# A change to a kernel

A Trainium2 kernel in Tile. Each change is traced through the code before it is run; then its result is given, and at the end why.

## The inputs

From the reference program:

~~~python
D_MODEL = 1024
BATCH = 1
SEQ = 512
DEPTH = 2
N_MIXERS = 2
N_CONV_LAYERS = (DEPTH + N_MIXERS - 1) // N_MIXERS
N_NSA_LAYERS = DEPTH // N_MIXERS
D_FF = 2816
CONV_WIDTH = 3
NSA_HEADS = 16
HEAD_DIM = D_MODEL // NSA_HEADS
NSA_GROUPS = 4
HEADS_PER_GROUP = NSA_HEADS // NSA_GROUPS
KV_DIM = NSA_GROUPS * HEAD_DIM
CMP_BLOCK = 32
CMP_STRIDE = 16
CMP_HIDDEN = 256
SEL_BLOCK = 64
SEL_TOP_N = 16
WINDOW = 512
Q_BLOCK = 128
REL_BUCKETS = 32
REL_MAX_DIST = 128
NSA_IN_DIM = NSA_HEADS * HEAD_DIM + 6 * KV_DIM + 3 * NSA_HEADS
RMS_EPS = 1e-6
NEG_INF = -1e30
FORCE = 1e9
HALF = 0.5
kernel_name = "hybrid_conv_nsa_macaron_adaln"
_drawn_inputs = setup_inputs
def setup_inputs(seed: int = 0) -> dict:
    key = jax.random.key(seed)
    ks = jax.random.split(key, 20)
    f32 = jnp.float32
    def nrm(k, shape, s):
        return jax.random.normal(k, shape, dtype=f32) * s
    return {
        "x": nrm(ks[0], (BATCH, SEQ, D_MODEL), 1.0),
        "c": nrm(ks[1], (BATCH, D_MODEL), 1.0),
        "norm_g": 1.0 + nrm(ks[2], (DEPTH, 3, D_MODEL), 0.02),
        "ada_w": nrm(ks[3], (DEPTH, D_MODEL, 9 * D_MODEL), 0.5 * D_MODEL ** -0.5),
        "ada_b": nrm(ks[4], (DEPTH, 9 * D_MODEL), 0.02),
        "ffn_w_in": nrm(ks[5], (DEPTH, 2, D_MODEL, 2 * D_FF), D_MODEL ** -0.5),
        "ffn_w_out": nrm(ks[6], (DEPTH, 2, D_FF, D_MODEL), D_FF ** -0.5),
        "conv_w_in": nrm(ks[7], (N_CONV_LAYERS, D_MODEL, 3 * D_MODEL), D_MODEL ** -0.5),
        "conv_w": nrm(ks[8], (N_CONV_LAYERS, CONV_WIDTH, D_MODEL), CONV_WIDTH ** -0.5),
        "conv_w_out": nrm(ks[9], (N_CONV_LAYERS, D_MODEL, D_MODEL), D_MODEL ** -0.5),
        "nsa_w_in": nrm(ks[10], (N_NSA_LAYERS, D_MODEL, NSA_IN_DIM), D_MODEL ** -0.5),
        "nsa_cmp_pos": nrm(ks[11], (N_NSA_LAYERS, CMP_BLOCK, HEAD_DIM), 0.5),
        "nsa_cmp_w1": nrm(ks[12], (N_NSA_LAYERS, 2, CMP_BLOCK * HEAD_DIM, CMP_HIDDEN), (CMP_BLOCK * HEAD_DIM) ** -0.5),
        "nsa_cmp_w2": nrm(ks[13], (N_NSA_LAYERS, 2, CMP_HIDDEN, HEAD_DIM), CMP_HIDDEN ** -0.5),
        "nsa_q_gain": 1.0 + nrm(ks[14], (N_NSA_LAYERS, HEAD_DIM), 0.02),
        "nsa_k_gain": 1.0 + nrm(ks[15], (N_NSA_LAYERS, 3, HEAD_DIM), 0.02),
        "nsa_w_out": nrm(ks[16], (N_NSA_LAYERS, D_MODEL, D_MODEL), D_MODEL ** -0.5),
        "rel_bias": nrm(ks[17], (REL_BUCKETS, NSA_HEADS), 0.5),
    }
def setup_inputs(seed=0):
    import zlib
    import numpy as np
    out = dict(_drawn_inputs(seed))
    spreads = {}
    factors = {'norm_g': 3.944,
     'nsa_q_gain': 62.695,
     'nsa_k_gain': 63.512,
     'rel_bias': 23.434,
     'nsa_cmp_pos': 7.433}
    for name, (base, spread) in spreads.items():
        noise = np.random.default_rng([zlib.crc32(name.encode()), seed]).standard_normal(out[name].shape)
        drawn = base * np.exp(spread * noise) if base else spread * noise
        out[name] = __import__('jax').numpy.asarray(drawn.astype(out[name].dtype))
    for name, factor in factors.items():
        out[name] = (out[name] * factor).astype(out[name].dtype)
    return out
~~~

## The kernel

This version passes the check below. Parts that the changes do not touch are left out, as marked.

~~~python
import math
from contextlib import ExitStack
import numpy as np
import concourse.bass as bass
import concourse.tile as tile
from concourse import mybir
from concourse.masks import make_identity
from concourse._compat import with_exitstack
F32 = mybir.dt.float32
F32R = mybir.dt.float32r
I32 = mybir.dt.int32
AF = mybir.ActivationFunctionType
ALU = mybir.AluOpType
AX = mybir.AxisListType
PSUM = bass.MemoryType.PSUM
DRAM = bass.MemoryType.DRAM
P = 128
D = 1024
T = 512
HT = T // 2
KD = D // P
FF = 2816
NJ = FF // P
PARTS = ((0, 8), (8, 15), (15, 22))
FOUR = ((0, 6), (6, 12), (12, 18), (18, 22))
NB = T // P
CW = 256
HD = 64
NHEAD = 16
NG = 4
NCMP = 31
NPAD = 32
TBL = 1024
NR = 16
EPS = 1e-6
MASK = 1e30
NSUB = 6
NMOD = 24
NADA = 24
FIRST = 3
GC0 = math.sqrt(2.0 / math.pi)
GC1 = 0.044715
RSQ = float(0x5F3759DF)
HALVES = ((0, HT), (HT, T))
@with_exitstack
def decoder_kernel(ctx, tc, xT, cT, ng, adaw, adab, ffi, ffo, cwi, cw, cwo,
                   nwi, nwg, pos, w1, w2, qg, kg, nwo, rb, onehot, rowok, out):
    nc = tc.nc
    def pool(es, name, bufs, **kw):
        kw.setdefault("reuse_waits", "tile")
        return es.enter_context(tc.tile_pool(name=name, bufs=bufs, **kw))
    cst = pool(ctx, "cst", 1)
    wp = pool(ctx, "wp", 4)
    tp = pool(ctx, "tp", 6)
    sp = pool(ctx, "sp", 3)
    dr = ctx.enter_context(tc.tile_pool(name="dr", bufs=1, space=DRAM))
    ps = None
    BANKS = {"mm": 6, "pr": 2, "nat": 2, "s": 2, "t": 2, "o": 2}
    def psum(name, tag="mm"):
        return ps.tile([P, T], F32, name=name, tag=tag, bufs=BANKS[tag])
    def new_psum():
        nonlocal ps
        ps_stack.pop_all().close()
        ps = pool(ps_stack, "ps", 1, space=PSUM)
    def tmp(name, n=T):
        return tp.tile([P, n], F32, name=name, tag="t", padded_shape=[P, T])
    ada_es = ctx.enter_context(ExitStack())
    ap = ada_es.enter_context(tc.tile_pool(name="ada", bufs=4))
    cond = ap.tile([P, D], F32, name="cond", bufs=1)
    nc.sync.dma_start(cond, bass.AP(tensor=cT.tensor, offset=cT.offset, ap=[[0, P], [1, D]]))
    x = [cst.tile([P, T], F32, name=f"x{d}") for d in range(KD)]
    ngs = cst.tile([P, NSUB * KD], F32, name="ngs")
    adabs = cst.tile([P, NSUB * NMOD], F32, name="adabs")
# ... lines 74 to 78 left out
    ident = cst.tile([P, P], F32, name="ident")
    make_identity(nc, ident)
    ones = cst.tile([P, P], F32, name="ones")
    nc.vector.memset(ones, 1.0)
    cws = cst.tile([P, 3 * KD], F32, name="cws")
    qgs = cst.tile([P, 1], F32, name="qgs")
    kgs = cst.tile([P, 3], F32, name="kgs")
    rowm = cst.tile([P, 1], F32, name="rowm")
    mods = cst.tile([P, NSUB * NMOD], F32, name="mods")
    nc.scalar.activation(cond, cond, AF.Silu)
    def mod(s, kind, d):
        c = s * NMOD + kind * KD + d
        return mods[:, c:c + 1]
    def ada_tile(ap, s, t, split=False):
        raw = ap.tile([P, D], F32, name="adaraw")
        nc.sync.dma_start(raw, adaw[s * NADA + t])
        m = mods[:, s * NMOD + t:s * NMOD + t + 1]
        if split:
            nc.gpsimd.tensor_tensor(raw, raw, cond, ALU.mult)
            nc.scalar.activation(raw, raw, AF.Copy, accum_out=m)
        else:
            nc.vector.tensor_tensor_reduce(out=raw, in0=raw, in1=cond, scale=1.0, scalar=0.0,
                                           op0=ALU.mult, op1=ALU.add, accum_out=m)
    def ada_scale(s, a, b):
        c = s * NMOD
        nc.vector.tensor_add(mods[:, c + a:c + b], mods[:, c + a:c + b], adabs[:, c + a:c + b])
        nc.vector.scalar_tensor_tensor(mods[:, c + a:c + b], mods[:, c + a:c + b], 1.0,
                                       ngs[:, s * KD + a:s * KD + b], op0=ALU.add, op1=ALU.mult)
    def ada_shift(s, a, b):
        c = s * NMOD + KD
        nc.vector.tensor_add(mods[:, c + a:c + b], mods[:, c + a:c + b], adabs[:, c + a:c + b])
    def ada_gate(s):
        c = s * NMOD + 2 * KD
        if s % 3 == 1:
            nc.vector.tensor_add(mods[:, c:c + KD], mods[:, c:c + KD], adabs[:, c:c + KD])
        else:
            nc.vector.tensor_add(mods[:, c:c + KD], mods[:, c:c + KD], adabs[:, c:c + KD])
            nc.vector.tensor_scalar(mods[:, c:c + KD], mods[:, c:c + KD], 0.5, None, op0=ALU.mult)
    def ada_first(ap, d):
        ada_tile(ap, 0, d)
        ada_tile(ap, 0, KD + d, d % 2 == 1)
        ada_scale(0, d, d + 1)
        ada_shift(0, d, d + 1)
    def ada_jobs(ap, s):
        lo = 2 * KD if s == 0 else 0
        jobs = [(lambda t=t: ada_tile(ap, s, t)) for t in range(lo, NADA)]
        def end():
            if s:
                ada_scale(s, 0, KD)
                ada_shift(s, 0, KD)
            ada_gate(s)
        return jobs + [end]
    def split(src, hi, lo):
        nc.scalar.activation(hi, src, AF.Copy)
        nc.vector.tensor_tensor(lo, src, hi, ALU.subtract)
    def mm3(o, sh, sl, mh, ml, first, last):
        nc.tensor.matmul(o, sh, mh, start=first, stop=False)
        nc.tensor.matmul(o, sh, ml, start=False, stop=False)
        nc.tensor.matmul(o, sl, mh, start=False, stop=last)
    def weights(src, nk, ncol, own=None):
        def part(name, dt, bufs):
            return (own or wp).tile([P, nk * ncol], dt, name=name, tag=name, padded_shape=[P, KD * P], bufs=bufs)
        hi, lo = part("whi", F32R, 3), part("wlo", F32R, 3)
        raw = part("wraw", F32, 3 if own is None else 2)
        nc.sync.dma_start(raw.rearrange("p (a n) -> p a n", a=src.shape[1]), src)
        split(raw, hi, lo)
        return [t.rearrange("p (k n) -> p k n", n=ncol) for t in (hi, lo)]
    def project(o, w, wc, h, ks, first, last, a=0, b=T):
        c = slice(wc * P, (wc + 1) * P)
        for n, (kw, k) in enumerate(ks):
            mm3(o, w[0][:, kw, c], w[1][:, kw, c], h[0][k][:, a:b], h[1][k][:, a:b],
                first and n == 0, last and n == len(ks) - 1)
    def rsqrt(v, n):
        def small(name, dt=F32):
            return sp.tile([P, n], dt, name=name, padded_shape=[P, 16], bufs=2)
# ... lines 154 to 165 left out
    class Norm:
        def __init__(self, s):
            self.s = s
            self.acc = tp.tile([P, T], F32, name="nacc", tag="nacc", bufs=1)
            self.n = [0, 0]
            self.pr = []
        def square(self, d, a, b, late):
            first = self.n[a // HT] == 0
            if first:
                nc.scalar.activation(self.acc[:, a:b], x[d][:, a:b], AF.Square)
            else:
                sq = tmp("sq", b - a)
                nc.scalar.activation(sq, x[d][:, a:b], AF.Square)
                eng = nc.vector if late else nc.gpsimd
                eng.tensor_tensor(self.acc[:, a:b], self.acc[:, a:b], sq, ALU.add)
            done = []
            for hf, (c0, c1) in enumerate(HALVES):
                if a <= c0 and c1 <= b:
                    self.n[hf] += 1
# ... lines 185 to 188 left out
        def finish(self, hfs):
            with tc.high_priority():
                n = 2 * len(hfs)
                self.pr += [psum("pr", "pr") for _ in hfs]
                pv = self.pr[hfs[0]]
                for t in range(n):
                    c = hfs[0] * HT + t * P
                    nc.tensor.matmul(pv[:, HT + t:HT + t + 1], self.acc[:, c:c + P], ones[:, 0:1], start=True, stop=True)
                v = sp.tile([P, n], F32, name="nv", tag="nv", padded_shape=[P, NB])
                nc.vector.tensor_scalar(v, pv[:, HT:HT + n], 1.0 / D, EPS, op0=ALU.mult, op1=ALU.add)
                r = rsqrt(v, n)
                for i, hf in enumerate(hfs):
                    dg = tmp("dg", HT).rearrange("p (a b) -> p a b", a=2)
                    for t in range(2):
                        nc.vector.tensor_scalar(dg[:, t, :], ident, r[:, 2 * i + t:2 * i + t + 1], None, op0=ALU.mult)
                    nc.tensor.matmul(self.pr[hf][:, 0:HT], ones, dg.rearrange("p a b -> p (a b)"), start=True, stop=True)
        def start(self):
            for d in range(KD):
                dst = self.acc if d == 0 else tmp("sq")
                nc.scalar.activation(dst, x[d], AF.Square)
                if d:
                    nc.vector.tensor_tensor(self.acc, self.acc, dst, ALU.add)
            self.all = psum("pr", "pr")
            pv = psum("pr", "pr")
            for t in range(NB):
                nc.tensor.matmul(pv[:, t:t + 1], self.acc[:, t * P:(t + 1) * P], ones[:, 0:1], start=True, stop=True)
            v = sp.tile([P, NB], F32, name="nv", tag="nv", padded_shape=[P, NB])
            nc.vector.tensor_scalar(v, pv[:, 0:NB], 1.0 / D, EPS, op0=ALU.mult, op1=ALU.add)
            r = rsqrt(v, NB)
            for hf in range(2):
                dg = tmp("dg", HT).rearrange("p (a b) -> p a b", a=2)
                for t in range(2):
                    nc.vector.tensor_scalar(dg[:, t, :], ident, r[:, 2 * hf + t:2 * hf + t + 1], None, op0=ALU.mult)
                nc.tensor.matmul(self.all[:, hf * HT:(hf + 1) * HT], ones, dg.rearrange("p a b -> p (a b)"),
                                 start=True, stop=True)
        def whole(self, d):
            sc, sh = mod(self.s, 0, d), mod(self.s, 1, d)
            xr = tmp("xr")
            nc.vector.tensor_mul(xr, x[d], self.all)
            nc.scalar.activation(self.hi[d], xr, AF.Identity, scale=sc, bias=sh)
            hf_ = tmp("hf")
            nc.scalar.activation(hf_, xr, AF.Identity, scale=sc, bias=sh)
            nc.vector.tensor_tensor(self.lo[d], hf_, self.hi[d], ALU.subtract)
        def alloc(self, hp):
            self.full = None
            self.hi = [hp.tile([P, T], F32R, name=f"hhi{d}") for d in range(KD)]
            self.lo = [hp.tile([P, T], F32R, name=f"hlo{d}") for d in range(KD)]
            return self.hi, self.lo
        def alloc_seven(self, tt, tq):
            self.full = tq.tile([P, KD, T], F32, name="hfull")
            self.t = [tq.tile([P, KD // 2, HT], F32, name=f"t{j}") for j in range(4)]
            self.th = [tt.tile([P, KD // 2, HT], F32R, name=f"th{j}") for j in range(4)]
            self.tl = [tt.tile([P, KD // 2, HT], F32R, name=f"tl{j}") for j in range(4)]
        def piece(self, d, hf):
            a, b = HALVES[hf]
            sc, sh = mod(self.s, 0, d), mod(self.s, 1, d)
            xr = tmp("xr", HT)
            nc.vector.tensor_mul(xr, x[d][:, a:b], self.pr[hf][:, 0:HT])
            hi = self.hi[d][:, a:b]
            nc.scalar.activation(hi, xr, AF.Identity, scale=sc, bias=sh)
            hf_ = tmp("hf", HT) if self.full is None else self.full[:, d, a:b]
            nc.vector.tensor_scalar(hf_, xr, sc, sh, op0=ALU.mult, op1=ALU.add)
            nc.vector.tensor_tensor(self.lo[d][:, a:b], hf_, hi, ALU.subtract)
        def quarters(self):
            n = KD // 2
            b11, b12 = self.full[:, 0:n, 0:HT], self.full[:, 0:n, HT:T]
            b21, b22 = self.full[:, n:KD, 0:HT], self.full[:, n:KD, HT:T]
            t = self.t
            nc.vector.tensor_tensor(t[0], b11, b12, ALU.subtract)
            nc.vector.tensor_tensor(t[2], b22, b12, ALU.subtract)
            nc.vector.scalar_tensor_tensor(t[1], t[0], -1.0, b22, op0=ALU.mult, op1=ALU.subtract)
            nc.vector.scalar_tensor_tensor(t[3], t[1], -1.0, b21, op0=ALU.mult, op1=ALU.subtract)
            for j in (2, 0, 3, 1):
                split(t[j], self.th[j], self.tl[j])
            self.blocks = [(lambda i, j=j: (self.th[j][:, i, :], self.tl[j][:, i, :])) for j in range(4)]
        def quarter(self, f, t):
            a, b = HALVES[t]
            return lambda i: (self.hi[f * KD // 2 + i][:, a:b], self.lo[f * KD // 2 + i][:, a:b])
    def residual(s, d, o, nrm, a=0, b=T, late=False):
        nc.vector.scalar_tensor_tensor(x[d][:, a:b], o[:, 0:b - a], mod(s, 2, d), x[d][:, a:b], op0=ALU.mult, op1=ALU.add)
        if nrm is not None:
            nrm.square(d, a, b, late)
        elif b == T:
            nc.sync.dma_start(out[d], x[d])
    def head_start(nrm, h, jobs):
        os = [psum("hs") for _ in jobs]
        def go(n, ks, a, b):
            for k in ks:
                w, wc, kw = jobs[n](k)
                project(os[n][:, a:b], w, wc, h, [(kw, k)], k == 0, k == KD - 1, a, b)
        for hf, (a, b) in enumerate(HALVES):
            for d in range(KD):
                nrm.piece(d, hf)
# ... lines 282 to 290 left out
        return os
    def tail(s, nrm, jobs, h, ahead):
        nxt = ahead() if ahead else None
        for a, b in HALVES:
            for d, w, wc, ks in jobs:
                o = psum("ty")
                project(o[:, 0:b - a], w, wc, h, ks, True, True, a, b)
                residual(s, d, o, nrm, a, b, True)
        return nxt
    def spread(jobs, n):
        left, total = [n], len(jobs)
        def fill():
            left[0] -= 1
            while len(jobs) * n > total * left[0]:
                jobs.pop(0)()
        return fill
    def ffn_in(f, j, c, own=None):
        return weights(ffi[f, j, c], KD, P, own)
    def ffn_out(f, d, m, j0, j1, own=None):
        src = ffo[f, d:d + m, :, j0 * P:j1 * P].rearrange("d p c -> p d c")
        return weights(src, m * (j1 - j0), P, own)
    class Hidden:
        def __init__(self, es, bufs):
            self.fa = pool(es, "fa", bufs, side="right")
            self.hi, self.lo = [], []
        def keep(self, af):
            hi = self.fa.tile([P, T], F32R, name="ahi", tag="a")
            lo = self.fa.tile([P, T], F32R, name="alo", tag="a")
            split(af, hi, lo)
            self.hi.append(hi)
            self.lo.append(lo)
        def activate(self, g, u):
            sg = tmp("sg")
            nc.scalar.activation(sg, g, AF.Silu)
            af = tmp("af")
            nc.vector.tensor_mul(af, sg, u)
            self.keep(af)
    def pair(f, j, h, own=None):
        gu = []
        for c in range(2):
            w = ffn_in(f, j, c, own if c else None)
            o = psum("gu")
            project(o, w, 0, h, [(k, k) for k in range(KD)], True, True)
            gu.append(o)
        return gu
    def ffn_first(s, f, nrm, nxt, extra, ahead, first, soon, own):
        with ExitStack() as es:
            hp = pool(es, "hp", 1)
# ... lines 339 to 343 left out
            def fill():
                early() if soon else late()
# ... lines 346 to 375 left out
    def ffn(s, f, nrm, nxt, w0, ahead):
        with ExitStack() as es:
# ... lines 378 to 385 left out
            def seven_products(j):
                QT = KD * P // 2
                quart = lambda c, k: ffi[f, j, c].rearrange("p k n -> p (k n)")[:, k * QT:(k + 1) * QT]
                raw = wp.tile([P, 2, QT], F32, name="wraw", tag="wraw", bufs=3)
                whi = wp.tile([P, 2, QT], F32R, name="whi", tag="whi", bufs=3)
                wlo = wp.tile([P, 2, QT], F32R, name="wlo", tag="wlo", bufs=3)
                qa = swa.tile([P, 2, QT], F32, name="qa", bufs=2)
                qb = swa.tile([P, 3, QT], F32, name="qb")
                ah_, al_ = (sw.tile([P, 2, QT], F32R, name=f"qa{e}", bufs=2) for e in "hl")
                bh_, bl_ = (sw.tile([P, 3, QT], F32R, name=f"qb{e}") for e in "hl")
                e = sw.tile([P, 4, HT], F32, name="e")
# ... lines 397 to 407 left out
                def product(o, w, b):
                    for i in range(KD // 2):
                        c = slice(i * P, (i + 1) * P)
                        mh, ml = b(i)
                        mm3(o, w[0][:, c], w[1][:, c], mh, ml, i == 0, i == KD // 2 - 1)
# ... lines 413 to 470 left out
    def conv(s, nrm, nxt, extra, w0, ahead, own):
        with ExitStack() as es:
# ... lines 473 to 479 left out
            for d in range(KD):
# ... lines 481 to 483 left out
                else:
                    os = []
                    for c in range(3):
                        w = weights(cwi[3 * d + c], KD, P, own if (d + c) % 2 else None)
                        o = psum("cv")
                        project(o, w, 0, h, ks, True, True)
                        os.append(o)
                    cg, v, b = os
                cs = tmp("cs")
                nc.scalar.activation(cs, cg, AF.Copy)
                u = ca.tile([P, T + 2], F32, name="u")
# ... lines 495 to 503 left out
                hi = ca.tile([P, T], F32R, name="zhi", bufs=KD)
                lo = ca.tile([P, T], F32R, name="zlo", bufs=KD)
# ... lines 506 to 510 left out
            h_es.close()
            tw = pool(es, "tw", 1)
            for d in range(KD - 3):
                w = weights(cwo[d], KD, P)
                o = psum("y")
                project(o, w, 0, z, ks, True, True)
                residual(s, d, o, nxt)
                fill()
            assert not extra
            return tail(s, nxt, [(d, weights(cwo[d], KD, P, tw), 0, ks) for d in range(KD - 3, KD)], z, ahead)
    tbl = dr.tile([2, P, TBL], F32, name="tbl")
    def bias_table():
        with tc.tile_pool(name="bt", bufs=1) as bt:
            oh = bt.tile([33, TBL], F32, name="oh")
            nc.sync.dma_start(oh, onehot)
            rbs = bt.tile([32, 16], F32, name="rbs")
            nc.sync.dma_start(rbs, rb)
            rbn = bt.tile([33, 16, NR], F32, name="rbn")
# ... lines 529 to 531 left out
            for A in range(2):
                ts = bt.tile([P, TBL], F32, name="ts")
                for c in range(2):
                    o = psum("pt")
                    nc.tensor.matmul(o, rbf[:, A * P:(A + 1) * P], oh[:, c * T:(c + 1) * T], start=True, stop=True)
                    nc.scalar.activation(ts[:, c * T:(c + 1) * T], o, AF.Copy)
                nc.sync.dma_start(tbl[A], ts)
    def nsa_in(c):
        return [weights(nwi[c, kh], KD // 2, CW) for kh in range(2)]
    def nsa(s, nrm, nxt, w0, ahead):
        with ExitStack() as es:
            na = pool(es, "na", 1, side="right")
            hpool = es.enter_context(ExitStack())
            hp = pool(hpool, "hp", 1)
            h = nrm.alloc(hp)
            kn = [[na.tile([P, 2, CW], F32, name=f"kn{b}{hf}") for hf in range(2)] for b in range(2)]
            vn = [[na.tile([P, NG, 2, HD], F32R, name=f"vn{b}{t}") for t in range(NB)] for b in range(2)]
            kch = na.tile([P, P], F32R, name="kch")
            kcl = na.tile([P, P], F32R, name="kcl")
            vcc = na.tile([P, 2, HD], F32R, name="vcc")
            gsb = na.tile([P, NB, 48], F32, name="gsb")
            qn = [None] * NG
            def natural(c, each):
                w = nsa_in(c)
                def half(hf):
                    o = psum("nat", "nat")
                    for t in range(2):
                        tk = slice((2 * hf + t) * P, (2 * hf + t + 1) * P)
                        oc = o[:, t * CW:(t + 1) * CW]
                        for k in range(KD):
                            wh, wl = w[k // 4]
                            mm3(oc, h[0][k][:, tk], h[1][k][:, tk], wh[:, k % 4, :], wl[:, k % 4, :],
                                k == 0, k == KD - 1)
                    each(hf, o)
                return [lambda: half(0), lambda: half(1)]
            def normed(dst):
                def each(hf, o):
                    sq = tmp("sq")
                    nc.scalar.activation(sq, o, AF.Square)
                    v = sp.tile([P, 8], F32, name="vq")
                    nc.vector.tensor_reduce(v, sq.rearrange("p (a b) -> p a b", b=HD), axis=AX.X, op=ALU.add)
                    nc.vector.tensor_scalar(v, v, 1.0 / HD, EPS, op0=ALU.mult, op1=ALU.add)
                    r = rsqrt(v, 8)
                    nc.vector.tensor_tensor(dst[hf].rearrange("p t (a b) -> p (t a) b", b=HD),
                                            o.rearrange("p (a b) -> p a b", b=HD),
                                            r[:, :, None].to_broadcast([P, 8, HD]), ALU.mult)
                return each
            def values(dst):
                def each(hf, o):
                    for t in range(2):
                        src = o[:, t * CW:(t + 1) * CW].rearrange("p (g e) -> p g e", e=HD)
                        d = dst[2 * hf + t]
                        split(src, d[:, :, 0, :], d[:, :, 1, :])
                return each
            def queries(g):
                qn[g] = [na.tile([P, 2, CW], F32, name=f"qn{g}{hf}", tag="qn", bufs=3) for hf in range(2)]
                return natural(g, normed(qn[g]))
            def query_steps(g):
                w = []
                for kh in range(2):
                    w.append(weights(nwi[g, kh], KD // 2, CW))
                    yield
                qn[g] = [na.tile([P, 2, CW], F32, name=f"qn{g}{hf}", tag="qn", bufs=3) for hf in range(2)]
                for hf in range(2):
                    o = psum("nat", "nat")
                    for t in range(2):
                        tk = slice((2 * hf + t) * P, (2 * hf + t + 1) * P)
                        oc = o[:, t * CW:(t + 1) * CW]
                        for k in range(KD):
                            wh, wl = w[k // 4]
                            mm3(oc, h[0][k][:, tk], h[1][k][:, tk], wh[:, k % 4, :], wl[:, k % 4, :],
                                k == 0, k == KD - 1)
                            if k % 4 == 3:
                                yield
                    normed(qn[g])(hf, o)
                yield
            def run(jobs):
                for j in jobs:
                    j()
            with ExitStack() as es2:
                compress, wv = compressor(es2, nrm, h, w0, kch, kcl, vcc, gsb)
                new_psum()
                run(queries(0))
                run(natural(8, normed(kn[0])))
                compress(0)
                run(natural(6, normed(kn[1])))
                run(natural(7, values(vn[1])))
                compress(1)
                run(natural(9, values(vn[0])))
                gates(es2, h, gsb)
            return attend(s, nxt, ahead, qn, kn, vn, kch, kcl, vcc, gsb, query_steps, hpool)
    def compressor(es, nrm, h, wk, kch, kcl, vcc, gsb):
            cm = pool(es, "cm", 1)
            wv = nsa_in(5)
            os = head_start(nrm, h, [(lambda k, w=w, A=A: (w[k // 4], A, k % 4)) for w in (wk, wv) for A in range(2)])
            poss = cm.tile([P, 16], F32, name="poss")
            nc.sync.dma_start(poss, pos)
            flh = cm.tile([P, 16, P], F32R, name="flh")
            fll = cm.tile([P, 16, P], F32R, name="fll")
            nc.gpsimd.memset(flh.bitcast(F32), 0.0)
            nc.gpsimd.memset(fll.bitcast(F32), 0.0)
            fhv = flh.rearrange("p i (g n) -> p i g n", g=NG)
            flv = fll.rearrange("p i (g n) -> p i g n", g=NG)
            t2s = []
            for kv in range(2):
                t2 = cm.tile([P, NG, T // 2], F32, name=f"t2{kv}")
# ... lines 638 to 644 left out
            def compress(kv):
                t2 = t2s[kv]
                for i in range(16):
                    src = t2[:, :, i:i + 8 * (NCMP - 1) + 1:8]
                    nc.scalar.activation(fhv[:, i, :, 0:NCMP], src, AF.Identity, bias=poss[:, i:i + 1])
                    nc.vector.scalar_tensor_tensor(flv[:, i, :, 0:NCMP], src, poss[:, i:i + 1], fhv[:, i, :, 0:NCMP],
                                                   op0=ALU.add, op1=ALU.subtract)
                ph = psum("ph", "nat")
                for c in range(4):
                    w = weights(w1[kv, c], KD // 2, CW)
                    for k in range(4):
                        i = c * 4 + k
                        mm3(ph[:, 0:CW], flh[:, i, :], fll[:, i, :], w[0][:, k, :], w[1][:, k, :], i == 0, i == 15)
                z = cm.tile([P, CW], F32, name="z")
                nc.vector.tensor_copy(z, ph[:, 0:CW])
                z3 = cm.tile([P, CW], F32, name="z3")
                nc.vector.tensor_mul(z3, z, z)
                nc.vector.tensor_scalar(z3, z3, GC1, 1.0, op0=ALU.mult, op1=ALU.add)
                nc.vector.tensor_mul(z3, z3, z)
                th = cm.tile([P, CW], F32, name="th")
                nc.scalar.activation(th, z3, AF.Tanh, scale=GC0)
                nc.vector.tensor_scalar(z, z, 0.5, None, op0=ALU.mult)
                hid = cm.tile([P, CW], F32, name="hid")
                nc.vector.scalar_tensor_tensor(hid, th, 1.0, z, op0=ALU.add, op1=ALU.mult)
                pht = psum("pht", "t")
                for c in range(2):
                    nc.tensor.transpose(pht[:, c * P:(c + 1) * P], hid[:, c * P:(c + 1) * P], ident)
                hT = cm.tile([P, 2, P], F32, name="hT")
                nc.vector.tensor_copy(hT.rearrange("p a b -> p (a b)"), pht[:, 0:2 * P])
                w2s = cm.tile([P, 2, HD], F32, name="w2s")
                nc.sync.dma_start(w2s, w2[kv])
                po = psum("po", "t")
                for c in range(2):
                    nc.tensor.matmul(po[:, 0:HD], hT[:, c, :], w2s[:, c, :], start=(c == 0), stop=(c == 1))
                if kv == 0:
                    ksq = cm.tile([P, HD], F32, name="ksq")
                    kss = cm.tile([P, 1], F32, name="kss")
                    nc.scalar.activation(ksq, po[:, 0:HD], AF.Square, accum_out=kss)
                    v = cm.tile([P, 1], F32, name="kv_")
                    nc.vector.tensor_scalar(v, kss, 1.0 / HD, EPS, op0=ALU.mult, op1=ALU.add)
                    r = rsqrt(v, 1)
                    kd = cm.tile([P, 2, HD], F32, name="kd")
                    for c in range(2):
                        nc.vector.tensor_scalar(kd[:, c, :], po[:, 0:HD], r, None, op0=ALU.mult)
                    pk = psum("pk", "t")
                    nc.tensor.transpose(pk[:, 0:P], kd.rearrange("p a b -> p (a b)"), ident)
                    nc.scalar.activation(kch, pk[:, 0:P], AF.Copy, scale=kgs[:, 2:3])
                    nc.vector.scalar_tensor_tensor(kcl, pk[:, 0:P], kgs[:, 2:3], kch, op0=ALU.mult, op1=ALU.subtract)
                else:
                    split(po[:, 0:HD], vcc[:, 0, :], vcc[:, 1, :])
            return compress, wv
    def gates(es, h, gsb):
            cm = pool(es, "gm", 1)
            o = psum("gl", "nat")
            w = weights(nwg, KD, P)
            project(o, w, 0, h, [(k, k) for k in range(KD)], True, True)
            e = cm.tile([48, T], F32, name="gle")
            nc.scalar.activation(e, o[0:48], AF.Exp, scale=-1.0)
            pg = psum("pg", "t")
            for t in range(NB):
                nc.tensor.transpose(pg[:, t * 48:(t + 1) * 48], e[:, t * P:(t + 1) * P], ident[0:48, 0:48])
            ge = cm.tile([P, NB * 48], F32, name="ge")
            nc.vector.tensor_scalar(ge, pg[:, 0:NB * 48], 1.0, None, op0=ALU.add)
            nc.vector.reciprocal(gsb.rearrange("p a b -> p (a b)"), ge)
    LOFF = {3: 0, 2: 512, 0: 896, 1: 1024}
    def attend(s, nxt, ahead, qn, kn, vn, kch, kcl, vcc, gsb, query_steps, hpool):
        oh, ol = [], []
        units = [(g, q, b) for g in range(NG) for q in range(NG) for b in range(2)]
        with ExitStack() as es:
            at = pool(es, "at", 1)
            vz = at.tile([P, NG, P], F32R, name="vz")
            nc.gpsimd.memset(vz.bitcast(F32), 0.0)
            lc = at.tile([P, NB, NG, NPAD], F32, name="lc")
            nc.gpsimd.memset(lc, MASK)
            tb = at.tile([P, NG, T], F32, name="tb")
            K = [[at.tile([P, T], F32R, name=f"k{b}{e}") for e in range(2)] for b in range(2)]
            Q = [at.tile([P, T], F32R, name=f"q{q}") for q in range(NG)]
            def turned(o, srcs, cols):
                for t in range(NB):
                    nc.tensor.transpose(o[:, t * P:(t + 1) * P], srcs[t // 2][:, t % 2, cols], ident)
            def table(g, q):
                n = g * NG + q
                for e in range(P // NR):
                    src = bass.AP(tensor=tbl.tensor, offset=tbl.offset + n * NR * TBL + P - 1 - NR * e,
                                  ap=[[TBL - 1, NR], [1, T]])
                    nc.sync.dma_start(tb[NR * e:NR * (e + 1), q, :], src)
            def keys(g, b):
                o = psum("pk", "nat")
                turned(o[0:HD], kn[b], slice(g * HD, (g + 1) * HD))
                hi, lo = K[b]
                gain = kgs[0:HD, b:b + 1]
                nc.scalar.activation(hi[0:HD], o[0:HD], AF.Copy, scale=gain)
                nc.scalar.activation(hi[HD:P], o[0:HD], AF.Copy, scale=gain)
                nc.vector.scalar_tensor_tensor(lo[0:HD], o[0:HD], gain, hi[0:HD], op0=ALU.mult, op1=ALU.subtract)
                nc.gpsimd.tensor_copy(lo[HD:P], lo[0:HD])
            def heads(g, pr):
                o = psum("pq", "nat")
                turned(o, qn[g], slice(pr * P, (pr + 1) * P))
                halves = [(Q[2 * pr + e], slice(e * HD, (e + 1) * HD), slice((1 - e) * HD, (2 - e) * HD)) for e in range(2)]
                for qt, mine, other in halves:
                    nc.scalar.activation(qt[mine], o[mine], AF.Copy, scale=qgs[mine])
                for qt, mine, other in halves:
                    nc.vector.scalar_tensor_tensor(qt[other], o[mine], qgs[mine], qt[mine],
                                                   op0=ALU.mult, op1=ALU.subtract)
            pcs = at.tile([P, NB, NG, NPAD], F32, name="pcs")
            pch = at.tile([P, T], F32R, name="pch")
            pcl = at.tile([P, T], F32R, name="pcl")
            fl = lambda a: a.rearrange("p i q n -> p (i q) n")
            def compressed(g):
                pc = psum("pc", "nat")
                gc = slice(g * NPAD, (g + 1) * NPAD)
                for i in range(NB):
                    for q in range(NG):
                        oc = pc[:, (i * NG + q) * NPAD:(i * NG + q + 1) * NPAD]
                        for n, m in enumerate((kch, kcl)):
                            nc.tensor.matmul(oc, Q[q][:, i * P:(i + 1) * P], m[:, gc], start=(n == 0), stop=(n == 1))
                    if i == 1:
                        yield
                pv = pc.rearrange("p (i q n) -> p i q n", i=NB, q=NG)
                for i in range(NB):
                    nb, c0 = 8 * i + 7, 415 - 128 * i
                    nc.vector.tensor_tensor(lc[:, i, :, 0:nb], pv[:, i, :, 0:nb],
                                            tb[:, :, c0:c0 + 16 * (nb - 1) + 1:16], ALU.add)
                mc = sp.tile([P, 16], F32, name="mc", bufs=2)
                nc.vector.tensor_reduce(mc, fl(lc), axis=AX.X, op=ALU.min)
                nc.vector.tensor_tensor(fl(pcs), fl(lc), mc[:, :, None].to_broadcast([P, 16, NPAD]), ALU.subtract)
                nc.scalar.activation(pcs, pcs, AF.Exp, scale=-1.0)
                yield
                sc = sp.tile([P, 16], F32, name="sc", bufs=2)
                nc.vector.tensor_reduce(sc, fl(pcs)[:, :, 0:NCMP], axis=AX.X, op=ALU.add)
                fc = sp.tile([P, NB, NG], F32, name="fc", bufs=2)
                nc.vector.reciprocal(fc.rearrange("p i q -> p (i q)"), sc)
                gv = gsb[:, :, g * 12:(g + 1) * 12].rearrange("p i (q r) -> p i q r", r=3)
                nc.vector.tensor_tensor(fc, fc, gv[:, :, :, 0], ALU.mult)
                nc.vector.tensor_scalar(fc[:, 0, :], fc[:, 0, :], rowm, None, op0=ALU.mult)
                nc.vector.tensor_tensor(fl(pcs), fl(pcs), fc.rearrange("p i q -> p (i q)")[:, :, None].to_broadcast([P, 16, NPAD]),
                                        ALU.mult)
                yield
                pt = psum("pct", "nat")
                for i in range(NB):
                    nc.tensor.transpose(pt[:, i * P:(i + 1) * P], pcs[:, i].rearrange("p q n -> p (q n)"), ident)
                split(pt, pch, pcl)
                for q in range(NG):
                    nc.gpsimd.tensor_copy(vz[q * NPAD:q * NPAD + NCMP, q, :],
                                          vcc[g * NPAD:g * NPAD + NCMP].rearrange("p a b -> p (a b)"))
                yield
            Ls, sts, pts, os = {}, {}, {}, {}
            def logits(u, c):
                g, q, b = units[u]
                if c == 0:
                    Ls[u] = at.tile([P, 1280], F32, name="L", bufs=3)
                    sts[u] = sp.tile([P, 2 * NB], F32, name="st")
# ... lines 797 to 805 left out
            def smallest(u, c, sps):
                g, q, b = units[u]
                off = 0
                for i in ((3,), (2, 0), (1,))[c]:
                    n = (i + 1) * P
                    nc.vector.tensor_tensor_reduce(out=Ls[u][:, LOFF[i]:LOFF[i] + n], in0=sps[:, off:off + n],
                                                   in1=tb[:, q, T - n:T], scale=1.0, scalar=3e38,
                                                   op0=ALU.add, op1=ALU.min, accum_out=sts[u][:, i:i + 1])
                    off += n
            def exponentials(u, c):
                st = sts[u]
                for i in ((3,), (2, 0), (1,))[c]:
                    l = Ls[u][:, LOFF[i]:LOFF[i] + (i + 1) * P]
                    nc.scalar.activation(l, l, AF.Exp, bias=st[:, i:i + 1], scale=-1.0,
                                         accum_out=st[:, NB + i:NB + i + 1])
            def scaled(u):
                g, q, b = units[u]
                r = sp.tile([P, NB], F32, name="r")
                nc.vector.reciprocal(r, sts[u][:, NB:2 * NB])
                f = sp.tile([P, NB], F32, name="f")
                nc.gpsimd.tensor_tensor(f, r, gsb[:, :, (g * 4 + q) * 3 + 2 - b], ALU.mult)
                for i in range(NB):
                    l = Ls[u][:, LOFF[i]:LOFF[i] + (i + 1) * P]
                    nc.gpsimd.tensor_scalar(l, l, f[:, i:i + 1], 0.0, op0=ALU.mult, op1=ALU.add)
            def turn(u, c):
                pt = psum("pt", "t")
                off, segs = 0, []
                for j in ((0,), (1, 3), (2,))[c]:
                    segs.append((j, off))
                    for i in range(j, NB):
                        cc = LOFF[i] + j * P
                        nc.tensor.transpose(pt[:, off:off + P], Ls[u][:, cc:cc + P], ident)
                        off += P
                hi = at.tile([P, off], F32R, name=f"pth{c}")
                lo = at.tile([P, off], F32R, name=f"ptl{c}")
# ... lines 841 to 843 left out
            def apply(u, c):
                g, q, b = units[u]
                hi, lo, segs = pts.pop((u, c))
                if b == 0 and c == 0:
                    os[g, q] = psum("o", "o")
                o = os[g, q]
                for j, cc in segs:
                    n = T - j * P
                    v = vn[b][j][:, g].rearrange("p a e -> p (a e)")
                    nc.tensor.matmul(o[:, j * P:T], v, hi[:, cc:cc + n], start=(b == 0 and j == 0), stop=False)
                    nc.tensor.matmul(o[:, j * P:T], v, lo[:, cc:cc + n], start=False, stop=False)
            def finish(u):
                g, q, b = units[u]
                if b == 0:
                    return
                o = os.pop((g, q))
                nc.tensor.matmul(o, vz[:, q, :], pch, start=False, stop=False)
                nc.tensor.matmul(o, vz[:, q, :], pcl, start=False, stop=True)
                e = q % 2
                if e == 0:
                    os["sum"] = at.tile([P, T], F32, name="osum")
                osum = os["sum"]
                mine, other = slice(e * HD, (e + 1) * HD), slice((1 - e) * HD, (2 - e) * HD)
                nc.scalar.activation(osum[mine], o[other], AF.Copy)
                nc.vector.tensor_tensor(osum[mine], o[mine], osum[mine], ALU.add)
                if e == 1:
                    hi = tp.tile([P, T], F32R, name="ohi", tag="t")
                    lo = tp.tile([P, T], F32R, name="olo", tag="t")
                    split(osum, hi, lo)
                    oh.append(hi)
                    ol.append(lo)
            def out_steps(g):
                for c in range(2):
                    w = weights(nwo[g, c], 2, T)
                    yield
                    for dd in range(4):
                        d = 4 * c + dd
                        y = psum("y", "nat")
                        project(y, w, dd, (oh, ol), [(k, 2 * g + k) for k in range(2)], True, True)
                        yield
                        yt = at.tile([P, T], F32, name="yt")
                        nc.scalar.activation(yt, y, AF.Copy, scale=mod(s, 2, d))
                        nc.gpsimd.tensor_tensor(x[d], x[d], yt, ALU.add)
            LEAD, N = 3, len(units)
            START = -LEAD - 2
            needed = {v: [] for v in range(START, N)}
            tables = {v: [] for v in range(START, N)}
            for g in range(NG):
                v0 = 8 * g
                c = compressed(g)
                for q in range(NG):
                    tables[max(v0 - 9 + 2 * q, START)].append((g, q))
                needed[v0 - 5].append(lambda g=g: heads(g, 0))
                needed[v0 - 4].append(lambda g=g: keys(g, 0))
                needed[v0 - 3].append(lambda g=g: keys(g, 1))
                needed[v0 - 2].append(lambda g=g: heads(g, 1))
                for v in (v0 - 2, v0 - 1, v0 - 1, v0):
                    needed[v].append(lambda c=c: next(c))
            shares = [(query_steps(1), START, 3), (query_steps(2), 3, 9), (out_steps(0), 9, 14),
                      (query_steps(3), 14, 19), (out_steps(1), 19, 24), (out_steps(2), 24, 30)]
            def share(v):
                for steps, v0, v1 in shares:
                    if v0 <= v < v1:
                        n = 11
                        return steps, n * (v - v0 + 1) // (v1 - v0) - n * (v - v0) // (v1 - v0), v == v1 - 1
                return None, 0, False
            for v in range(START, N):
                a, b, u = v + LEAD, v + 1, v
                steps, n, end = share(v)
                todo = needed[v] + [lambda: next(steps, None)] * n
                def fill(left):
                    for _ in range(-(-len(todo) // left)):
                        todo.pop(0)()
                for c in range(3):
# ... lines 918 to 929 left out
                    if 0 <= b < N:
                        low()
                    if 0 <= a < N:
                        exponentials(a, c)
                    fill(3 - c)
                for g, q in tables[v]:
                    table(g, q)
                if end:
                    for _ in steps:
                        pass
        hpool.close()
        new_psum()
        w = [weights(nwo[3, c], 2, T) for c in range(2)]
        o = (oh, ol)
        ys = [psum("y") for _ in range(4)]
        for d in range(4):
            project(ys[d], w[0], d, o, [(0, 6)], True, False)
        for d in range(4):
            project(ys[d], w[0], d, o, [(1, 7)], False, True)
            residual(s, d, ys[d], nxt)
        return tail(s, nxt, [(d, w[1], d - 4, [(0, 6), (1, 7)]) for d in range(4, KD)], o, ahead)
    ps_stack = ctx.enter_context(ExitStack())
    new_psum()
    nrm = Norm(0)
    nrm.start()
    todo = [j for s in range(NSUB) for j in ada_jobs(ap, s)]
    def upto(s, n=0):
        m = len(todo) - (NSUB - s) * (NADA + 1) + n
        part, todo[:] = todo[:m], todo[m:]
        return part
    def small():
        nc.sync.dma_start(cws, cw)
        nc.sync.dma_start(qgs, qg)
        nc.sync.dma_start(kgs, kg)
        nc.sync.dma_start(rowm, rowok)
        nc.vector.tensor_scalar(qgs, qgs, -0.125, None, op0=ALU.mult)
        bias_table()
    def ffn_ahead(f):
        return lambda: [ffn_in(f, j, c) for j, c in ((0, 0), (0, 1), (1, 0))]
    nxt = Norm(1)
    soon = upto(1)
    w = ffn_first(0, 0, nrm, nxt, [small] + upto(2, NADA // 2), lambda: [weights(cwi[c], KD, P) for c in range(3)],
                  lambda d: ada_first(ap, d), soon, ap)
    nrm, nxt = nxt, Norm(2)
    w = conv(1, nrm, nxt, upto(6), w, ffn_ahead(1), ap)
    ada_es.close()
    nrm, nxt = nxt, Norm(3)
    w = ffn(2, 1, nrm, nxt, w, ffn_ahead(2))
    nrm, nxt = nxt, Norm(4)
    w = ffn(3, 2, nrm, nxt, w, lambda: nsa_in(4))
    nrm, nxt = nxt, Norm(5)
    w = nsa(4, nrm, nxt, w, ffn_ahead(3))
    ffn(5, 3, nxt, None, w, None)
def _tiles(w, kt, cols):
    k, n = w.shape
    kc = k // (kt * P)
    return w.reshape(kc, kt, P, n // cols, cols).transpose(3, 0, 2, 1, 4)
def _buckets():
    m = np.arange(TBL)
    dist = 511 - m
    n = np.maximum(dist, 0)
    nf = np.maximum(n, 1).astype(np.float32)
    large = 16 + (np.log(nf / np.float32(16)) / np.float32(math.log(8.0)) * np.float32(16)).astype(np.int32)
    large = np.minimum(large, 31)
    b = np.where(n < 16, n, large)
    oh = np.zeros((33, TBL), np.float32)
    oh[b, m] = 1.0
    oh[32, dist < 0] = 1.0
    return oh
def _layout(v):
    a = {k: np.asarray(t) for k, t in v.items()}
# ... lines 1001 to 1024 left out
    r["qg"] = np.tile(a["nsa_q_gain"][0], 2)[:, None]
    kg = a["nsa_k_gain"][0]
    r["kg"] = np.stack([np.tile(kg[i], 2) for i in (2, 1, 0)], axis=1)
    r["nwo"] = _tiles(a["nsa_w_out"][0], 2, T).transpose(1, 0, 2, 3, 4)
    r["rb"] = a["rel_bias"]
    r["onehot"] = _buckets()
    r["rowok"] = (np.arange(P) >= 31).astype(np.float32)[:, None]
    return {k: np.ascontiguousarray(t) for k, t in r.items()}
def kernel(**inputs):
    import concourse.bacc as _bacc
    from concourse.bass_utils import run_bass_kernel_spmd as _run
    nc = _bacc.Bacc("TRN2", target_bir_lowering=False, num_devices=1)
    arrays, args = {}, {}
    for name, a in _layout(inputs).items():
        arrays[f"in_{name}"] = a
        args[name] = nc.dram_tensor(f"in_{name}", a.shape, mybir.dt.from_np(a.dtype), kind="ExternalInput").ap()
    args["out"] = nc.dram_tensor("out_0", [KD, P, T], F32, kind="ExternalOutput").ap()
    with tile.TileContext(nc) as tc:
        decoder_kernel(tc, **args)
    r = _run(nc, [arrays], core_ids=[0])
# ... lines 1045 to 1047 left out
~~~

## The check

Each version is built for the chip and then run in the instruction-level simulator with its race detector on. The run must end, and the outputs must be finite and agree with the reference within bounds. A version can fail by a data race, a semaphore race, a deadlock, NaN or inf, wrong values, a read of memory that it has not written, or a refusal by the build. The simulator fills memory that was never written with NaN and refuses most reads of bytes that still belong to an earlier tile. Tile gives a tile its slot at its first write; tiles of one tag take their slots in the order in which the code first writes them, while other ready work may be reordered; a deadlock over slots is found when the kernel is built.

## Change 1, to the kernel above

~~~diff
--- before.py
+++ after.py
@@ -135,10 +135,10 @@
         nc.tensor.matmul(o, sh, mh, start=first, stop=False)
         nc.tensor.matmul(o, sh, ml, start=False, stop=False)
         nc.tensor.matmul(o, sl, mh, start=False, stop=last)
-    def weights(src, nk, ncol, own=None):
+    def weights(src, nk, ncol, own=None, held=3):
         def part(name, dt, bufs):
             return (own or wp).tile([P, nk * ncol], dt, name=name, tag=name, padded_shape=[P, KD * P], bufs=bufs)
-        hi, lo = part("whi", F32R, 3), part("wlo", F32R, 3)
+        hi, lo = part("whi", F32R, held), part("wlo", F32R, held)
         raw = part("wraw", F32, 3 if own is None else 2)
         nc.sync.dma_start(raw.rearrange("p (a n) -> p a n", a=src.shape[1]), src)
         split(raw, hi, lo)
@@ -619,7 +619,7 @@
                 compress(1)
                 run(natural(9, values(vn[0])))
                 gates(es2, h, gsb)
-            return attend(s, nxt, ahead, qn, kn, vn, kch, kcl, vcc, gsb, query_steps, hpool)
+            return attend(es, s, nxt, ahead, qn, kn, vn, kch, kcl, vcc, gsb, query_steps, hpool)
     def compressor(es, nrm, h, wk, kch, kcl, vcc, gsb):
             cm = pool(es, "cm", 1)
             wv = nsa_in(5)
@@ -707,18 +707,20 @@
             nc.vector.tensor_scalar(ge, pg[:, 0:NB * 48], 1.0, None, op0=ALU.add)
             nc.vector.reciprocal(gsb.rearrange("p a b -> p (a b)"), ge)
     LOFF = {3: 0, 2: 512, 0: 896, 1: 1024}
-    def attend(s, nxt, ahead, qn, kn, vn, kch, kcl, vcc, gsb, query_steps, hpool):
+    def attend(nsa_es, s, nxt, ahead, qn, kn, vn, kch, kcl, vcc, gsb, query_steps, hpool):
         oh, ol = [], []
+        ow = pool(nsa_es, "ow", 1, side="right")
         units = [(g, q, b) for g in range(NG) for q in range(NG) for b in range(2)]
         with ExitStack() as es:
             at = pool(es, "at", 1)
-            vz = at.tile([P, NG, P], F32R, name="vz")
-            nc.gpsimd.memset(vz.bitcast(F32), 0.0)
             lc = at.tile([P, NB, NG, NPAD], F32, name="lc")
             nc.gpsimd.memset(lc, MASK)
             tb = at.tile([P, NG, T], F32, name="tb")
             K = [[at.tile([P, T], F32R, name=f"k{b}{e}") for e in range(2)] for b in range(2)]
             Q = [at.tile([P, T], F32R, name=f"q{q}") for q in range(NG)]
+            pcs = at.tile([P, NB, NG, NPAD], F32, name="pcs")
+            vz = at.tile([P, NG, P], F32R, name="vz")
+            nc.gpsimd.memset(vz.bitcast(F32), 0.0)
             def turned(o, srcs, cols):
                 for t in range(NB):
                     nc.tensor.transpose(o[:, t * P:(t + 1) * P], srcs[t // 2][:, t % 2, cols], ident)
@@ -746,7 +748,6 @@
                 for qt, mine, other in halves:
                     nc.vector.scalar_tensor_tensor(qt[other], o[mine], qgs[mine], qt[mine],
                                                    op0=ALU.mult, op1=ALU.subtract)
-            pcs = at.tile([P, NB, NG, NPAD], F32, name="pcs")
             pch = at.tile([P, T], F32R, name="pch")
             pcl = at.tile([P, T], F32R, name="pcl")
             fl = lambda a: a.rearrange("p i q n -> p (i q) n")
@@ -867,8 +868,9 @@
                 nc.scalar.activation(osum[mine], o[other], AF.Copy)
                 nc.vector.tensor_tensor(osum[mine], o[mine], osum[mine], ALU.add)
                 if e == 1:
-                    hi = tp.tile([P, T], F32R, name="ohi", tag="t")
-                    lo = tp.tile([P, T], F32R, name="olo", tag="t")
+                    pl, tag = (ow, f"o{len(oh)}") if len(oh) in (4, 5) else (tp, "t")
+                    hi = pl.tile([P, T], F32R, name="ohi", tag=tag if pl is tp else "h" + tag)
+                    lo = pl.tile([P, T], F32R, name="olo", tag=tag if pl is tp else "l" + tag)
                     split(osum, hi, lo)
                     oh.append(hi)
                     ol.append(lo)
@@ -900,7 +902,7 @@
                 for v in (v0 - 2, v0 - 1, v0 - 1, v0):
                     needed[v].append(lambda c=c: next(c))
             shares = [(query_steps(1), START, 3), (query_steps(2), 3, 9), (out_steps(0), 9, 14),
-                      (query_steps(3), 14, 19), (out_steps(1), 19, 24), (out_steps(2), 24, 30)]
+                      (query_steps(3), 14, 19), (out_steps(1), 19, 30)]
             def share(v):
                 for steps, v0, v1 in shares:
                     if v0 <= v < v1:
@@ -939,15 +941,17 @@
                         pass
         hpool.close()
         new_psum()
-        w = [weights(nwo[3, c], 2, T) for c in range(2)]
-        o = (oh, ol)
-        ys = [psum("y") for _ in range(4)]
-        for d in range(4):
-            project(ys[d], w[0], d, o, [(0, 6)], True, False)
-        for d in range(4):
-            project(ys[d], w[0], d, o, [(1, 7)], False, True)
-            residual(s, d, ys[d], nxt)
-        return tail(s, nxt, [(d, w[1], d - 4, [(0, 6), (1, 7)]) for d in range(4, KD)], o, ahead)
+        with ExitStack() as es:
+            tw = pool(es, "tw", 1)
+            w = [[weights(nwo[g, c], 2, T, tw, 4) for c in range(2)] for g in (2, 3)]
+            w0 = ahead()
+            for a, b in HALVES:
+                for d in range(KD):
+                    o = psum("ty")
+                    for k in range(4):
+                        project(o[:, 0:b - a], w[k // 2][d // 4], d % 4, (oh, ol), [(k % 2, 4 + k)], k == 0, k == 3, a, b)
+                    residual(s, d, o, nxt, a, b, True)
+        return w0
     ps_stack = ctx.enter_context(ExitStack())
     new_psum()
     nrm = Norm(0)
~~~

### Trace

1. The hunks in order.
- `weights` gets `held=3`, which sets `bufs` for tags `whi` and `wlo`.
- `nsa` passes `es` to `attend`.
- `attend` opens pool `ow` on the right side in the caller's stack. Inside `at`, `vz` and its memset move behind `Q`, and `pcs` moves in front of `vz`.
- The old `pcs` line goes.
- `finish` puts entries 4 and 5 of `oh`/`ol` in `ow` under tags `ho4`, `lo4`, `ho5`, `lo5`. The others stay in `tp` under `t`.
- `shares` drops `out_steps(2)` and stretches `out_steps(1)` to 19..30.
- The end of `attend` loads four weight pairs into a new left pool `tw`, calls `ahead()`, then projects over entries 4..7 by halves.

2. `held`. Existing callers keep 3. The new caller passes `own=tw`, so `whi` and `wlo` have 4 slots and `wraw` has 2. Four pairs are made (g = 2, 3; c = 0, 1) and all four live until the loop ends: four slots each, none reused. The third raw waits only for the first raw's `split`, which depends on nothing later. No cycle over slots.

3. Names and pool nesting. `es` in `nsa` is the outer stack; `es2` is already closed, so `cm` and `gm` are gone when `ow` opens. The outer stack holds `na`, `hpool`, `ow`, so `ow` leaves before `na`, which is right for two right-side pools. On the left, `at` sits on `hp`; `at` closes at the end of its block, then `hpool.close()`, then `tw` opens and closes. The nesting holds.

4. Does `ow` still fit beside `at`? It adds 4 x 2048 = 8192 bytes at the fullest point, so the sum is needed in bytes per partition.
- `cst`: x 16384, ngs 192, adabs 576, ident and ones 1024, cws 96, three small ones rounded to 96, mods 576 = 18944.
- `wp`: 9 x 4096 = 36864. `tp`: 6 x 2048 + 2048 = 14336.
- `sp`: the printed names give 864; `rsqrt`'s names are left out, at 128 each, perhaps 640.
- `na`: kn 8192, vn 16384, kch/kcl 1024, vcc 512, gsb 768, qn 6144 = 33024. `ow` 8192. `hp` 32768.
- `at`: vz, lc, pcs 6144; tb, K, Q 24576; pch/pcl 4096; L 15360; pth/ptl 2 x (2048 + 2048 + 1024) = 10240; osum and yt 4096 = 64512.

The total is about 210144. The Trainium skill's SBUF page gives 224 KiB active less 16 KiB of DMA scratch, which is 212992. About 2.8 KB stays free. The `ada` pool is closed before. Unseen lines of `logits` and `turn` could add tiles, which is not shown; the printed tiles fit.

5. Space of `tw`: 8 x 4096 + 2 x 4096 = 40960, with `hp` (32768) and `at` (64512) gone. It overlays `hp` and the first 8 KiB of `at`, where `lc` and `tb` now come first. Tile holds each first write for the releases of the old tiles there. The last readers of `lc` and `tb` belong to the units, and none depends on `tw`.

6. The moved `vz` and `pcs`. Who writes before the first read? `vz` is still memset whole before any `compressed(g)` copies `vcc` into it, and `finish` reads it only afterwards. `pcs` is fully written by the `tensor_tensor` subtract over all 16 x 32 columns. Only the declaration order changed.

7. The tags in `finish`. `len(oh)` is taken before the appends, and entries append once per odd q at b = 1: u = 3, 7, 11, 15, 19, 23, 27, 31. Entry 4 (u = 19) gives `ho4`/`lo4`; entry 5 (u = 23) gives `ho5`/`lo5`. Each is written once by `split` and read in the final loop. They stay allocated, because `ow` lives in `nsa`'s stack.

8. `shares`. For `out_steps(1)`, v = 19..29, n = 11: `11*(v-18)//11 - 11*(v-19)//11` = 1 step per v. The generator has 2 x (1 + 4) = 10 yields, so the eleventh `next` runs the last `yt` and add. At v = 19, w for c = 0; at v = 24, the last add of c = 0 and w for c = 1; at v = 29, the end. At v = 30 and 31 no share matches and zero steps are taken. It reads entries 2 and 3, both made by u = 15.

9. Does holding entries 2 and 3 until v = 29 starve tag `t` of 6 slots? `query_steps(3)` takes 2, 2, 2, 2, 3 steps at v = 14..18, so its two `sq` tiles come at v = 17 and 18 and are released at once. Entries 2 and 3 hold 4 slots. Entry 6 at u = 27 needs two, and two are free. Entry 7 at u = 31 needs two, and the four are released after v = 29. If slots went strictly in turn, entry 6 would wait for entry 2's last reads at v = 28 and 29. Those are projects into `nat` banks which need neither `osum` nor entry 6, so they can go ahead. No cycle either way. Before the change, entry 5 faced the same four held plus two of entry 4, so the pressure is not raised.

10. In the closing loop entries 6 and 7 hold 4 of the `t` slots through both halves, leaving 2 for `sq` and `dg`. Each `square` uses one `sq`, and `finish` for one half uses one `dg`. These move on without the held tiles being released. Closed.

11. Values of the closing loop. k = 0..3 uses `w[k // 2][d // 4]`, column block `d % 4`, row block `k % 2`, source `4 + k`. For k = 1, d = 5: `nwo[2,1]`, rows of block 1, columns 128..255, entry 5, which matches `out_steps` with 2g + k = 5. For k = 3, d = 7: `nwo[3,1]`, block 1, entry 7. Groups 0 and 1 are added by `out_steps`, groups 2 and 3 here: each once. The gate is `mod(s, 2, d)` in both.

12. Accumulation. `start` is set only at k = 0 on the first matmul and `stop` only at k = 3. Each `o` is its own bank with 256 columns, as the PSUM page's rule on first matmuls wants. Banks: mm 6 + pr 2 = 8.

13. The norm by halves. Does `square` still start `acc` properly? For a = 0, `n[0] == 0` at d = 0 writes columns 0..255; for a = 256, `n[1] == 0` writes 256..511. Both halves get all 8 terms. When `finish` is called is in left-out lines of `square`; its per-half form is what `tail` already drives.

14. `x[d]` is updated by GpSimd in `out_steps(1)` and then by VectorE in `residual`: tracked accesses, ordered by Tile. `ahead()` takes three pairs in `wp`, and `w0` is returned in place of `tail`'s `nxt`.

15. Weighing: no step found a fault. The tightest spot is the SBUF total of step 4, with about 2.8 KB left, exposed only to the left-out lines. The riskiest new access is entry 6 in tag `t` while entries 2 and 3 are held; step 9's slot count closes it. The forecast is that the version passes.

Verdict before the run: it passes the check (chance of passing: 85 in 100).

### Result

The version passed the check. It also gave the right result on a Trainium2 chip.

## Why change 1 passed

A near version deadlocked:

~~~text
DeadlockException: Deadlock detected!
Tile whi_17311 (needed by I-17315, InstActivation from kernel.py::132) is waiting for a slot of tag 'whi' (without tag= or offset=, a tile's tag is its name) of pool 'wp' (bufs=3); all of that tag's slots are held by whi_16933, whi_16939, whi_16945.
Tile wraw_17711 (needed by I-17725, InstDMACopy from kernel.py::401) is waiting for a slot of tag 'wraw' (without tag= or offset=, a tile's tag is its name) of pool 'wp' (bufs=3); all of that tag's slots are held by wraw_17313, wraw_17611, wraw_17642.
[cut]
~~~

From that version to this one:

~~~diff
--- before.py
+++ after.py
@@ -620,5 +620,5 @@
                 run(natural(9, values(vn[0])))
                 gates(es2, h, gsb)
-            return attend(s, nxt, ahead, qn, kn, vn, kch, kcl, vcc, gsb, query_steps, hpool)
+            return attend(es, s, nxt, ahead, qn, kn, vn, kch, kcl, vcc, gsb, query_steps, hpool)
     def compressor(es, nrm, h, wk, kch, kcl, vcc, gsb):
             cm = pool(es, "cm", 1)
@@ -708,6 +708,7 @@
             nc.vector.reciprocal(gsb.rearrange("p a b -> p (a b)"), ge)
     LOFF = {3: 0, 2: 512, 0: 896, 1: 1024}
-    def attend(s, nxt, ahead, qn, kn, vn, kch, kcl, vcc, gsb, query_steps, hpool):
+    def attend(nsa_es, s, nxt, ahead, qn, kn, vn, kch, kcl, vcc, gsb, query_steps, hpool):
         oh, ol = [], []
+        ow = pool(nsa_es, "ow", 1, side="right")
         units = [(g, q, b) for g in range(NG) for q in range(NG) for b in range(2)]
         with ExitStack() as es:
@@ -868,6 +869,7 @@
                 nc.vector.tensor_tensor(osum[mine], o[mine], osum[mine], ALU.add)
                 if e == 1:
-                    hi = tp.tile([P, T], F32R, name="ohi", tag="t")
-                    lo = tp.tile([P, T], F32R, name="olo", tag="t")
+                    pl, tag = (ow, f"o{len(oh)}") if len(oh) in (4, 5) else (tp, "t")
+                    hi = pl.tile([P, T], F32R, name="ohi", tag=tag if pl is tp else "h" + tag)
+                    lo = pl.tile([P, T], F32R, name="olo", tag=tag if pl is tp else "l" + tag)
                     split(osum, hi, lo)
                     oh.append(hi)
~~~

The tight place is tag `t` of pool `tp`, six slots. The closing loop reads `(oh, ol)` entries 4 to 7 up to its second half, so all four pairs, eight tiles, must be live at once. `pl, tag = (ow, f"o{len(oh)}") if len(oh) in (4, 5) else (tp, "t")` puts entries 4 and 5 under four tags of their own, and `pool(nsa_es, "ow", 1, side="right")` lives past `at`. Only entries 6 and 7 then occupy `t` in the loop, leaving two slots for `sq` and `dg`.

In the near version all four pairs asked for `t`. Entries 4, 5 and 6 fill six slots; entry 7 needs two more, while the loop's later groups, which hold the others, need entry 7.

The printed message names `whi` and `wraw` of `wp`, not `t`. Likely these are knock-on waits: `w0 = ahead()` takes the three `wp` sets, freed only by the next FFN, which waits for the closing loop's residuals; the `wraw` tile waiting at `kernel.py::401` is likely one of that FFN's. The lines naming `t` are likely in the cut part. The rule, that a tile waits for a free slot of its tag, comes from the message and the check's text.

The trace in hindsight. Steps 7, 9 and 10 decided it: entries 4 and 5 leave `t`, and 6 and 7 leave two slots. Two details are false. Step 9: "entry 2's last reads at v = 28 and 29"; the tenth step, at v = 28, makes the last `project`, and v = 29 only copies `y` and adds. Step 10: "Each `square` uses one `sq`"; the first of each half writes `self.acc` directly and uses none. Neither alters the count's result.

Step 4's total recounts to 210144, but its 640 for `rsqrt` is a guess and `logits` and `turn` are partly unseen; the build settles that it fits. Step 13 rested on the left-out lines of `square`; the pass settles them too.

To carry over. When a change defers the last read of tiles that share a tag with temporaries, count the tiles live together at the reading loop, plus the temporaries needed to finish it, against that tag's slots.
